# A change to a kernel

A Trainium2 kernel in raw Bass. Each change is traced through the code before it is run; then its result is given, and at the end why.

## The inputs

From the reference program:

~~~python
D_MODEL = 2048
BATCH = 1
SEQ = 256
DEPTH = 2
CHUNK = 64
EPS = 1e-6
RET_HEADS = 8
RET_DK = 128
RET_DV = 128
RET_QK_WIDTH = RET_HEADS * RET_DK
RET_WIDTH = RET_HEADS * RET_DV
LRU_WIDTH = D_MODEL // 2
LRU_BLOCKS = 8
LRU_BW = LRU_WIDTH // LRU_BLOCKS
CONV_WIDTH = 4
LRU_C = 8.0
HYB_IN = 2 * RET_QK_WIDTH + 2 * RET_WIDTH + 2 * LRU_WIDTH
HYB_OUT = RET_WIDTH + LRU_WIDTH
ROPE_BASE = 10000.0
ATT_HEADS = 32
ATT_KV = 4
ATT_GROUP = ATT_HEADS // ATT_KV
ATT_HD = 64
ATT_QKV = (ATT_HEADS + 2 * ATT_KV) * ATT_HD
WINDOW = 128
WIN_CHUNKS = WINDOW // CHUNK
FF = 4 * D_MODEL
N_EVEN = (DEPTH + 1) // 2
N_ODD = DEPTH // 2
kernel_name = 'hybrid_retention_rglru_swa_sink_trunk'
_drawn_inputs = setup_inputs
def setup_inputs(seed: int = 0) -> dict:
    key = jax.random.key(seed)
    ks = jax.random.split(key, 20)
    f32 = jnp.float32
    nrm = lambda k, shape, scale: jax.random.normal(k, shape, f32) * scale
    u = jax.random.uniform(ks[10], (N_EVEN, LRU_WIDTH), f32, 0.9, 0.999)
    a0 = u ** (1.0 / LRU_C)
    lam = jnp.log(a0) - jnp.log1p(-a0)
    return {
        'x': nrm(ks[0], (BATCH, SEQ, D_MODEL), 1.0),
        'norm_mix_w': 1.0 + nrm(ks[1], (DEPTH, D_MODEL), 0.02),
        'norm_mlp_w': 1.0 + nrm(ks[2], (DEPTH, D_MODEL), 0.02),
        'final_norm_w': 1.0 + nrm(ks[3], (D_MODEL,), 0.02),
        'hyb_w_in': nrm(ks[4], (N_EVEN, D_MODEL, HYB_IN), D_MODEL ** -0.5),
        'ret_norm_w': 1.0 + nrm(ks[5], (N_EVEN, RET_WIDTH), 0.02),
        'lru_conv_w': nrm(ks[6], (N_EVEN, CONV_WIDTH, LRU_WIDTH), CONV_WIDTH ** -0.5),
        'lru_conv_b': nrm(ks[7], (N_EVEN, LRU_WIDTH), 0.01),
        'lru_w_a': nrm(ks[8], (N_EVEN, LRU_BLOCKS, LRU_BW, LRU_BW), LRU_BW ** -0.5),
        'lru_b_a': nrm(ks[9], (N_EVEN, LRU_WIDTH), 0.01),
        'lru_w_x': nrm(ks[11], (N_EVEN, LRU_BLOCKS, LRU_BW, LRU_BW), LRU_BW ** -0.5),
        'lru_b_x': nrm(ks[12], (N_EVEN, LRU_WIDTH), 0.01),
        'lru_lambda': lam,
        'hyb_w_out': nrm(ks[13], (N_EVEN, HYB_OUT, D_MODEL), HYB_OUT ** -0.5),
        'attn_w_qkv': nrm(ks[14], (N_ODD, D_MODEL, ATT_QKV), D_MODEL ** -0.5),
        'attn_sinks': nrm(ks[15], (N_ODD, ATT_HEADS), 0.5),
        'attn_w_out': nrm(ks[16], (N_ODD, ATT_HEADS * ATT_HD, D_MODEL), (ATT_HEADS * ATT_HD) ** -0.5),
        'mlp_w_up': nrm(ks[17], (DEPTH, D_MODEL, FF), D_MODEL ** -0.5),
        'mlp_w_down': nrm(ks[18], (DEPTH, FF, D_MODEL), FF ** -0.5),
    }
def setup_inputs(seed=0):
    import zlib
    import numpy as np
    out = dict(_drawn_inputs(seed))
    spreads = {}
    factors = {'norm_mix_w': 2.779,
     'final_norm_w': 8.704,
     'ret_norm_w': 6.304,
     'lru_conv_b': 3.024,
     'lru_b_a': 64.0,
     'lru_b_x': 64.0,
     'attn_sinks': 64.0,
     'norm_mlp_w': 8.0}
    for name, (base, spread) in spreads.items():
        noise = np.random.default_rng([zlib.crc32(name.encode()), seed]).standard_normal(out[name].shape)
        drawn = base * np.exp(spread * noise) if base else spread * noise
        out[name] = __import__('jax').numpy.asarray(drawn.astype(out[name].dtype))
    for name, factor in factors.items():
        out[name] = (out[name] * factor).astype(out[name].dtype)
    return out
~~~

## The kernel

This version passes the check below. Parts that the changes do not touch are left out, as marked.

~~~python
from contextlib import ExitStack
import numpy as np
import concourse.bass as bass
from concourse import mybir
from concourse.alu_op_type import AluOpType as ALU
ACT = mybir.ActivationFunctionType
F32 = mybir.dt.float32
F32R = mybir.dt.float32r
AX_X = mybir.AxisListType.X
P = 128
QUAD = 32
QUADRANTS = P // QUAD
D_MODEL = 2048
SEQ = 256
TT = SEQ // P
KT = D_MODEL // P
NB = 512
COLS = D_MODEL // NB
FF = 4 * D_MODEL
CHUNKS = FF // D_MODEL
CHUNK = 64
EPS = 1e-6
RET_HEADS = 8
RET_DK = 128
HG = NB // RET_DK
LRU_BLOCKS = 8
LG = LRU_BLOCKS // 2
TAPS = 4
LRU_C = 8.0
GELU_2C = 2.0 * float(np.sqrt(2.0 / np.pi))
HD = 64
GROUP = 8
KV = 4
PAIRS = GROUP // 2
SCALE = HD ** -0.5
MASKED = -1e30
DECAY_W = SEQ + P
UNITS = 4
HALVES = 8
RING = 4
AHEAD = 4
MIX_IN = [("xb", 0), ("gate", 0), ("q", 0), ("k", 0), ("v", 0), ("g", 0),
          ("xb", 1), ("gate", 1), ("q", 1), ("k", 1), ("v", 1), ("g", 1)]
MIX_COL = {"q": 0, "k": 2, "v": 4, "g": 6, "xb": 8, "gate": 10}
RESIDUAL = [("res", j) for j in range(COLS)]
def mlp_blocks(last_kind):
    blocks = []
    for c in range(CHUNKS):
        blocks += [("up", j) for j in range(COLS)]
        blocks += [(last_kind if c == CHUNKS - 1 else "down", j) for j in range(COLS)]
    return blocks
BLOCKS = (MIX_IN + RESIDUAL + mlp_blocks("res")
          + [("kv", 0)] + [("aq", g) for g in range(KV)] + RESIDUAL + mlp_blocks("fin"))
NBLK = len(BLOCKS)
MIX_OUT0 = len(MIX_IN)
MLP0 = MIX_OUT0 + COLS
QKV0 = MLP0 + 2 * CHUNKS * COLS
ATT_OUT0 = QKV0 + 1 + KV
MLP1 = ATT_OUT0 + COLS
PERIOD = 2 * COLS
NORM_OF = [0] * MIX_OUT0 + [None] * COLS + [1] * 32 + [2] * (1 + KV) + [None] * COLS + [3] * 32
BY_ACT = {"xb", "gate", "q", "k", "v", "g", "kv", "aq", "up"}
TURNED = {"xb", "gate", "q", "k", "g", "kv", "aq", "up", "res"}
BY_QUADRANT = {"up", "res"}
SPLIT = {"g", "up", "res"}
PLAIN = TURNED - SPLIT
FROM_STAGE = {"xb", "gate", "kv", "aq"}
TURN_AT = {"aq": 0, "q": 4, "k": 4, "g": 4, "xb": 2, "gate": 2, "kv": 2}
QUADRANTS_AT = {"up": {1: 4, 2: 6, 3: 6}, "res": {1: 4, 2: 6, 3: 6}}
STATIONARY_STARTS = ({MIX_OUT0, MLP0, QKV0, ATT_OUT0, MLP1}
                     | {m + PERIOD * c + COLS for m in (MLP0, MLP1) for c in range(CHUNKS)})
WOVEN = ({MIX_OUT0, QKV0, ATT_OUT0}
         | {m + COLS * n for m in (MLP0, MLP1) for n in range(2 * CHUNKS)})
WOVEN_ORDER = ([(0, k) for k in range(6)] + [(1, 0), (1, 1), (0, 6), (0, 7)]
               + [(1, k) for k in range(2, 8)])
def piece(b, k):
    for first in (b, b - 1):
        if first in WOVEN:
            d, h = WOVEN_ORDER[HALVES * (b - first) + k]
            return first + d, h
    return b, k
def late(b):
    return 2 if b in WOVEN else 0
LRU_IN_SLOT = {2: 0, 3: 1, 4: 2, 5: 3, 8: 4, 9: 5, 10: 6, 11: 7}
LRU_BEFORE = {2: 4, 4: 6, 5: 8}
def lru_steps(b, k):
    return [(LRU_IN_SLOT[b - d], d * HALVES + k) for d in (1, 0) if b - d in LRU_IN_SLOT]
ATT_LATE = 1
def total(kinds, each):
    out = [0]
    for kind, _ in BLOCKS:
        out.append(out[-1] + (each if kind in kinds else 0))
    return out
INIT_HALVES = 2 * COLS
N_EVAC_ACT = total(BY_ACT, TT)
N_EVAC_DVE = total({"res", "down", "fin"}, TT)
N_TURNED = total(TURNED, 2)
N_SPLIT = total(SPLIT, 2)
def out_at(kind, b):
    return (max(QUADRANTS_AT[kind]) if kind in BY_QUADRANT else TURN_AT[kind]) + 1 + late(b)
N_SQUARED = total({"up"}, TT)
N_SUMS = total({"res", "fin"}, TT)
class Slot:
    def __init__(self, b, i=None):
        self.b, self.i = b, i
    def plus(self, start, per):
        return start if self.i is None else self.i * per + start
    def halves(self, n):
        return self.plus(self.b * HALVES + n, PERIOD * HALVES)
    def count(self, table, at, more=0):
        x = self.b + at
        per = table[x + PERIOD] - table[x] if self.i is not None else 0
        return self.plus(table[x] + more, per)
def run_slots(engine, body):
    def line(first, last):
        for b in range(first, last):
            body(Slot(b))
    line(0, MLP0 + 1)
    with engine.Fori(0, CHUNKS - 1) as i:
        for b in range(MLP0 + 1, MLP0 + 1 + PERIOD):
            body(Slot(b, i))
    line(MLP0 + 1 + PERIOD * (CHUNKS - 1), MLP1 + 1)
    with engine.Fori(0, CHUNKS - 1) as i:
        for b in range(MLP1 + 1, MLP1 + 1 + PERIOD):
            body(Slot(b, i))
    line(MLP1 + 1 + PERIOD * (CHUNKS - 1), NBLK)
def row_groups(b):
    return [0, 2, 3, 1] if MIX_OUT0 <= b < MIX_OUT0 + COLS else [0, 1, 2, 3]
def rope_table():
    half = RET_DK // 2
    freqs = (np.float32(10000.0) ** (-np.arange(half, dtype=np.float32) / np.float32(half))).astype(np.float32)
    ang = np.arange(SEQ, dtype=np.float32)[:, None] * freqs[None, :]
    return np.concatenate([np.cos(ang), np.sin(ang)], axis=1).astype(np.float32)
def decay_table():
    g = 1.0 - 2.0 ** (-5.0 - np.arange(RET_HEADS))
    l, j = np.arange(SEQ)[:, None], np.arange(SEQ)[None, :]
    sees = (l // CHUNK) <= (j // CHUNK)
    d = np.where(sees[None], g[:, None, None] ** np.abs(j - l)[None], 0.0) * RET_DK ** -0.5
    return np.concatenate([d[:, :P, :], d[:, P:, P:]], axis=2).astype(np.float32)
def build(nc, t):
    ctx = ExitStack()
    with ctx:
        def sb(name, shape, dt=F32):
            return ctx.enter_context(nc.sbuf_tensor(name, shape, dt))
        def sem(name):
            return ctx.enter_context(nc.semaphore(name))
        raw = sb("raw", [P, UNITS, KT // UNITS, NB])
        w_hi = sb("w_hi", [P, RING, 2, NB], F32R)
        w_lo = sb("w_lo", [P, RING, 2, NB], F32R)
        a_hi = sb("a_hi", [P, KT, SEQ], F32R)
        a_lo = sb("a_lo", [P, KT, SEQ], F32R)
# ... lines 152 to 154 left out
        stage = sb("stage", [P, TT, NB])
        turn = sb("turn", [P, TT, NB])
# ... lines 157 to 166 left out
        AREA = 12300
        area = sb("area", [P, AREA])
        place = {"at": 0}
        def take(*shape):
            n = int(np.prod(shape))
            at = place["at"]
            place["at"] = at + n
            assert place["at"] <= AREA, (place["at"], AREA)
            v = area[:, at:at + n]
            if len(shape) == 2:
                v = v.rearrange("p (a b) -> p a b", a=shape[0])
            if len(shape) == 3:
                v = v.rearrange("p (a b c) -> p a b c", a=shape[0], b=shape[1])
            return v
        decay = take(HG, DECAY_W)
        gate_w = take(2, LG, P)
        xb_t = take(LG, TAPS - 1 + SEQ)
        gate_t = take(LG, SEQ)
        q_t = take(HG, SEQ)
        k_t = take(HG, SEQ)
# ... lines 187 to 201 left out
        kk_t = take(KV, SEQ)
        qq_t = take(PAIRS, SEQ)
# ... lines 204 to 214 left out
        acc = ctx.enter_context(nc.psum_tensor("acc", [P, 2, TT, NB], F32))
        bank = ctx.enter_context(nc.psum_tensor("bank", [P, 4, NB], F32))
# ... lines 217 to 229 left out
        evac_act = sem("evac_act")
# ... lines 231 to 234 left out
        turned = sem("turned")
        turned_hi = sem("turned_hi")
        turned_out = sem("turned_out")
# ... lines 238 to 240 left out
        rinv_ready = sem("rinv_ready")
# ... lines 242 to 285 left out
        V_NORM = [0, KT, 2 * KT, 3 * KT]
        V_RET, V_CONV = 4 * KT, 4 * KT + 8
        V_CB, V_BA, V_BX, V_LAM = V_CONV + 32, V_CONV + 40, V_CONV + 48, V_CONV + 56
        def vec(c):
            return vecs[:, c:c + 1]
        def next_norm(b):
            return {MIX_OUT0: 1, MLP0: 2, ATT_OUT0: 3, MLP1: 4}[
                max(s for s in (MIX_OUT0, MLP0, ATT_OUT0, MLP1) if s <= b)]
        def stationary(b):
            from_b = (MIX_OUT0 <= b < MLP0 or ATT_OUT0 <= b < MLP1
                      or BLOCKS[b][0] == "down" or (b >= MLP0 and BLOCKS[b][0] in ("res", "fin")))
            return (b_hi, b_lo) if from_b else (a_hi, a_lo)
        def target(b):
            kind, j = BLOCKS[b]
            if kind == "up":
                return b_hi, b_lo, COLS * j, None
            if kind == "g":
                return b_hi, b_lo, HG * j, V_RET + HG * j
            return a_hi, a_lo, COLS * j, V_NORM[next_norm(b)] + COLS * j
        block = ctx.enter_context(nc.Block())
        @block.sync
        def _(sp):
            x_dram = t["x"].rearrange("a (t p) d -> p (a t) d", p=P)
            sp.dma_start(ident[:, :], t["ident"]).then_inc(ident_loaded, 16)
            def load_x(j):
                sp.dma_start(x[:, :, j * NB:(j + 1) * NB], x_dram[:, :, j * NB:(j + 1) * NB]).then_inc(x_loaded[j], 16)
            def load(slot, view):
                for q in range(UNITS):
                    b, k = piece(slot.b, 2 * q)
                    if slot.b == 0:
                        load_x(q)
                    else:
                        sp.wait_ge(lo_ready, slot.halves(2 * q + 2 - HALVES))
                    sp.dma_start(raw[:, q], view(row_groups(b)[k // 2], b - slot.b)).then_inc(raw_loaded[q], 16)
            def units(w):
                return w.rearrange("(g k p) (c n) -> c g p k n", p=P, k=KT // UNITS, n=NB)
# ... lines 322 to 360 left out
        def _(pool):
            nc.gpsimd.memset(xb_t[:, :, 0:TAPS - 1], 0.0).then_inc(zeroed, 1)
            rows = [("norm_mlp_w", 0, KT), ("norm_mix_w", 1, 2 * KT), ("norm_mlp_w", 1, 3 * KT)]
            for name, layer, r0 in rows:
                pool.dma_start(vec_rows[r0:r0 + KT, 0, :],
                               t[name][layer].rearrange("(k p) -> k p", p=P)).then_inc(vecs_loaded, 16)
            for name, r0, n in (("ret_norm_w", 0, 8), ("lru_conv_w", 8, 32), ("lru_conv_b", 40, 8),
                                ("lru_b_a", 48, 8), ("lru_b_x", 56, 8), ("lru_lambda", 64, 8)):
                src = t[name][0]
                src = src.rearrange("w (k p) -> (w k) p", p=P) if name == "lru_conv_w" else \
                    src.rearrange("(k p) -> k p", p=P)
                pool.dma_start(vec_rows[r0:r0 + n, 1, :], src).then_inc(vecs_loaded, 16)
            pool.dma_start(rope[:, :, :], t["rope"].rearrange("(t p) d -> p t d", p=P)).then_inc(rope_loaded, 16)
            def load_gate_w(half):
                for m, name in enumerate(("lru_w_a", "lru_w_x")):
                    pool.dma_start(gate_w[:, m], t[name][0, half * LG:(half + 1) * LG].rearrange(
                        "n c d -> c n d")).then_inc(gate_w_loaded, 16)
            def load_decay(half):
                pool.dma_start(decay[:, :, :], t["decay"][half * HG:(half + 1) * HG].rearrange(
                    "h p j -> p h j")).then_inc(decay_loaded, 16)
# ... lines 381 to 383 left out
            links = [0]
            def link(ins):
                links[0] += 1
                ins.then_inc(pool_chain, 1)
                pool.wait_ge(pool_chain, links[0])
            for n in range(LRU_BLOCKS):
                if n == LG:
# ... lines 391 to 393 left out
                    load_decay(1)
                pool.wait_ge(turned_out, INIT_HALVES + N_TURNED[1 + 6 * (n // LG) + 1])
                if n > 0:
                    pool.wait_ge(lru_done, n)
                g = gate_t[:, n % LG, :]
                link(nc.gpsimd.tensor_tensor(gel[:, :], g, g, ALU.mult))
                link(nc.gpsimd.tensor_scalar(gel[:, :], gel[:, :], 0.044715, 1.0, ALU.mult, ALU.add))
                nc.gpsimd.tensor_tensor(gel2[:, :], gel[:, :], g, ALU.mult).then_inc(poly_done, 1)
                pool.wait_ge(gelsig_done, n + 1)
                nc.gpsimd.tensor_tensor(gel2[:, :], gel[:, :], g, ALU.mult).then_inc(gelu_done, 1)
            pool.wait_ge(turned_out, INIT_HALVES + N_TURNED[MIX_OUT0])
            pool.dma_start(sink.rearrange("p g h -> p (g h)"), t["attn_sinks"][0].partition_broadcast(P)
                           ).then_inc(late_loaded, 16)
            pool.dma_start(final_w[:, :], t["final_norm_w"].partition_broadcast(P)).then_inc(final_loaded, 16)
        @block.scalar
        def _(act):
            def cut_hi(slot, n):
                d, h = divmod(n, HALVES)
                if slot.b * HALVES + n >= NBLK * HALVES:
                    return
                if h % 2 == 0:
                    act.wait_ge(raw_loaded[h // 2], slot.plus(16 * (slot.b + d + 1), 16 * PERIOD))
                if slot.b * HALVES + n >= RING:
                    act.wait_ge(half_used, slot.halves(n - RING + 1))
                nc.scalar.activation(w_hi[:, h % RING], raw[:, h // 2, 2 * (h % 2):2 * (h % 2) + 2, :],
                                     ACT.Copy).then_inc(hi_ready, 1)
            def turned_parts(hi, kt, scale, n_turned, n_banks, by_quadrant=False):
                act.wait_ge(turned, n_turned)
                src = (turn if by_quadrant else bank)[:, n_banks, :].rearrange("p (k s) -> p k s", k=2)
                if scale is None:
                    nc.scalar.activation(hi[:, kt:kt + 2, :], src, ACT.Copy).then_inc(turned_hi, 1)
                else:
                    nc.scalar.activation(hi[:, kt, :], src[:, 0, :], ACT.Copy, scale=vec(scale))
                    nc.scalar.activation(hi[:, kt + 1, :], src[:, 1, :], ACT.Copy,
                                         scale=vec(scale + 1)).then_inc(turned_hi, 1)
            def square_sums(norm, j):
                for tt in range(TT):
                    if (norm, j, tt) != (0, 0, 0):
                        act.wait_ge(summed, TT * (COLS * norm + j) + tt)
                    nc.scalar.activation(junk[:, :], x[:, tt, j * NB:(j + 1) * NB], ACT.Square,
                                         accum_out=sums[:, norm, tt, j:j + 1]).then_inc(summed, 1)
            def root(norm):
                act.wait_ge(ms_ready, norm + 1)
                nc.scalar.activation(rms[:, norm, :], ms[:, norm, :], ACT.Sqrt).then_inc(rms_ready, 1)
            def leave(slot, kind, j):
                b = slot.b - 1
                act.wait_ge(half_used, slot.halves(late(b)))
                norm = NORM_OF[b]
                act.wait_ge(rinv_ready, norm + 1)
                for tt in range(TT):
                    src = acc[:, b % 2, tt, :]
                    s = rinv[:, norm, tt:tt + 1]
                    if kind == "g":
                        nc.scalar.activation(sig_g[:, tt, :], src, ACT.Sigmoid, scale=s).then_inc(sig_g_done, 1)
                    if kind == "v":
                        ins = nc.scalar.activation(v_tok[:, tt, :], src, ACT.Copy, scale=s)
                    elif kind == "kv":
                        nc.scalar.activation(v_att[:, tt, :], src[:, KV * HD:], ACT.Copy, scale=s)
                        ins = nc.scalar.activation(
                            stage[:, tt, :].rearrange("p (g two d) -> p g two d", g=KV, two=2),
                            src[:, 0:KV * HD].rearrange("p (g d) -> p g d", g=KV).unsqueeze(2)
                            .broadcast_to([P, KV, 2, HD]), ACT.Copy, scale=s)
                    else:
                        ins = nc.scalar.activation(stage[:, tt, :], src, ACT.Relu if kind == "up" else ACT.Copy, scale=s)
                    ins.then_inc(evac_act, 1)
                if kind == "up":
                    for tt in range(TT):
                        act.wait_ge(evac_act, slot.count(N_EVAC_ACT, -1, tt + 1))
                        nc.scalar.activation(stage[:, tt, :], stage[:, tt, :], ACT.Square).then_inc(squared, 1)
            def lru(n, step):
                if step == 5:
                    act.wait_ge(gates_done, n + 1)
                    act.wait_ge(soft_ready, 1)
                    for m, col in enumerate((V_BA, V_BX)):
                        nc.scalar.activation(ri[:, m, :], bank[:, 3, m * SEQ:(m + 1) * SEQ], ACT.Sigmoid,
                                             bias=vec(col + n)).then_inc(sig_done, 1)
                    act.wait_ge(poly_done, n + 1)
                    nc.scalar.activation(gel[:, :], gel2[:, :], ACT.Sigmoid, scale=GELU_2C).then_inc(gelsig_done, 1)
                if step == 6:
                    act.wait_ge(sig_done, 2 * n + 1)
                    nc.scalar.activation(a_lru[:, :], ri[:, 0, :], ACT.Exp,
                                         scale=soft[:, 6, n:n + 1]).then_inc(a_done, 1)
                    nc.scalar.activation(th[:, :], ri[:, 0, :], ACT.Tanh,
                                         scale=soft[:, 7, n:n + 1]).then_inc(th_done, 1)
                if step == 7:
                    act.wait_ge(th_safe, n + 1)
                    nc.scalar.activation(th[:, :], th[:, :], ACT.Sqrt).then_inc(root_done, 1)
                if step == 9:
                    act.wait_ge(lru_done, n + 1)
                    nc.scalar.activation(b_hi[:, 8 + n, :], h_lru[:, :], ACT.Copy).then_inc(lru_hi, 1)
            def retention(half, k):
                if k == 4:
                    act.wait_ge(ret_out, half + 1)
                    for tt in range(TT):
                        nc.scalar.activation(o_tok[:, tt, :], bank[:, tt, :], ACT.Copy).then_inc(ret_evac, 1)
                if k == 6:
                    act.wait_ge(ret_ms_ready, half + 1)
                    nc.scalar.activation(ret_ms[:, :], ret_ms[:, :], ACT.Sqrt).then_inc(ret_rms_ready, 1)
            def attention(g, k):
                for tt in range(TT) if k == 3 else ():
                    n = TT * g + tt
                    act.wait_ge(max_done, n + 1)
                    for h in range(GROUP):
                        s = bank[:, 2 - 2 * tt + h // PAIRS, P * (h % PAIRS):P * (h % PAIRS) + P]
                        nc.scalar.activation(probs[:, tt, h, :], s, ACT.Exp, scale=SCALE,
                                             bias=neg_m[:, tt, h:h + 1], accum_out=den[:, tt, h:h + 1])
                    nc.scalar.activation(den_s[:, tt, :], den_s[:, tt, :], ACT.Exp).then_inc(exp_done, 1)
                for tt in range(TT) if k == 6 + ATT_LATE else ():
                    act.wait_ge(att_done, TT * g + tt + 1)
                    nc.scalar.activation(b_hi[:, PAIRS * g:PAIRS * (g + 1), tt * P:(tt + 1) * P],
                                         bank[:, 2 - 2 * tt, :].rearrange("p (q s) -> p q s", q=PAIRS),
                                         ACT.Copy).then_inc(att_hi, 1)
            def post(slot, k):
                b = slot.b - 1
                if b < 0:
                    return
                kind, j = BLOCKS[b]
                if k == late(b) and kind in BY_ACT:
                    leave(slot, kind, j)
                if k == 1 + late(b) and kind in ("res", "fin"):
                    act.wait_ge(evac_dve, slot.count(N_EVAC_DVE, 0))
                    square_sums(next_norm(b), j)
                if kind in SPLIT and k == out_at(kind, b):
                    hi, _, kt, scale = target(b)
                    for m in range(2):
                        turned_parts(hi, kt + 2 * m, None if scale is None else scale + 2 * m,
                                     slot.count(N_TURNED, -1, INIT_HALVES + m + 1), m, kind in BY_QUADRANT)
                if k == 4 and kind == "res" and j == COLS - 1:
                    root(next_norm(b))
            act.dma_start(vec_rows[0:KT, 0, :],
                          t["norm_mix_w"][0].rearrange("(k p) -> k p", p=P)).then_inc(norm0_loaded, 16)
            act.wait_ge(vecs_ready, 1)
            def x_parts(j):
                for m in range(2):
                    turned_parts(a_hi, COLS * j + 2 * m, COLS * j + 2 * m, 2 * j + m + 1, 2 * (j % 2) + m)
            for j in range(2):
                x_parts(j)
                cut_hi(Slot(0), 2 * j)
                cut_hi(Slot(0), 2 * j + 1)
            def first_slot(k):
                if k in (0, 2):
                    x_parts(2 + k // 2)
                if 3 <= k < 3 + COLS:
                    square_sums(0, k - 3)
                if k == 7:
                    root(0)
            def body(slot):
                for k in range(HALVES):
                    post(slot, k)
                    b = slot.b
                    if slot.i is None and b == 0:
                        first_slot(k)
                    if slot.i is None and b == 1 and k == 4:
                        act.wait_ge(vecs_ready, 2)
                        act.wait_ge(soft_abs, 1)
                        nc.scalar.activation(soft[:, 1, :], soft[:, 0, :], ACT.Exp, scale=-1.0).then_inc(soft_exp, 1)
                    if slot.i is None and b - 1 >= 0 and b - 1 < NBLK:
                        kind, j = BLOCKS[b - 1]
                        for n, step in lru_steps(b, k):
                            lru(n, step)
                        if kind == "v":
                            retention(j, k)
                        if kind == "aq":
                            attention(j, k)
                    cut_hi(slot, AHEAD + k)
            run_slots(act, body)
            last = slice((COLS - 1) * NB, COLS * NB)
            for tt in range(TT):
                act.wait_ge(evac_dve, N_EVAC_DVE[NBLK - 1] + tt + 1)
                act.wait_ge(summed, N_SUMS[NBLK - 1] + TT * COLS + tt)
                nc.scalar.activation(junk[:, :], x[:, tt, last], ACT.Square,
                                     accum_out=sums[:, 4, tt, COLS - 1:COLS]).then_inc(summed, 1)
                act.wait_ge(ms_ready, 5 + tt)
                nc.scalar.activation(rms[:, 4, tt:tt + 1], ms[:, 4, tt:tt + 1], ACT.Sqrt).then_inc(rms_ready, 1)
                act.wait_ge(rinv_ready, 5 + tt)
                act.wait_ge(weighted, TT * (COLS - 1))
                for j in (0, 2):
                    xs = x[:, tt, j * NB:(j + 1) * NB]
                    nc.scalar.activation(xs, xs, ACT.Copy, scale=rinv[:, 4, tt:tt + 1]).then_inc(y_act, 1)
        @block.vector
        def _(dve):
            links = [0]
            def link(ins):
                links[0] += 1
                ins.then_inc(chain, 1)
                dve.wait_ge(chain, links[0])
            def cut_lo(slot, n):
                h = n % HALVES
                if slot.b * HALVES + n >= NBLK * HALVES:
                    return
                dve.wait_ge(hi_ready, slot.halves(n + 1))
                nc.vector.tensor_tensor(w_lo[:, h % RING], raw[:, h // 2, 2 * (h % 2):2 * (h % 2) + 2, :],
                                        w_hi[:, h % RING].bitcast(F32), ALU.subtract).then_inc(lo_ready, 1)
            def turned_parts(hi, lo, kt, scale, n_split, n_banks, by_quadrant=False):
                dve.wait_ge(turned_hi, n_split)
                src = (turn if by_quadrant else bank)[:, n_banks, :].rearrange("p (k s) -> p k s", k=2)
                if scale is None:
                    nc.vector.tensor_tensor(lo[:, kt:kt + 2, :], src, hi[:, kt:kt + 2, :].bitcast(F32),
                                            ALU.subtract).then_inc(turned_out, 1)
                else:
                    for e in range(2):
                        ins = nc.vector.scalar_tensor_tensor(
                            lo[:, kt + e, :], src[:, e, :], vec(scale + e), hi[:, kt + e, :].bitcast(F32),
                            ALU.mult, ALU.subtract)
                    ins.then_inc(turned_out, 1)
            def mean_square(norm, n_sums):
                dve.wait_ge(summed, n_sums)
                link(nc.vector.tensor_reduce(ms[:, norm, :], sums[:, norm, :, :], AX_X, ALU.add))
                nc.vector.tensor_scalar(ms[:, norm, :], ms[:, norm, :], 1.0 / D_MODEL, EPS,
                                        ALU.mult, ALU.add).then_inc(ms_ready, 1)
            def weigh(j):
                dve.wait_ge(final_loaded, 16)
                for tt in range(TT):
                    dve.wait_ge(summed, N_SUMS[NBLK - COLS + j] + TT * COLS + tt + 1)
                    xs = x[:, tt, j * NB:(j + 1) * NB]
                    nc.vector.tensor_tensor(xs, xs, final_w[:, j * NB:(j + 1) * NB], ALU.mult).then_inc(weighted, 1)
            def inverse(norm):
                dve.wait_ge(rms_ready, norm + 1)
                nc.vector.reciprocal(rinv[:, norm, :], rms[:, norm, :]).then_inc(rinv_ready, 1)
# ... lines 613 to 645 left out
            def lru(n, step):
                xb = xb_t[:, n % LG, :]
                if step == 2:
                    link(nc.vector.tensor_scalar(xc[:, :], xb[:, 0:SEQ], vec(V_CONV + n), vec(V_CB + n),
                                                 ALU.mult, ALU.add))
                    for tap in range(1, TAPS):
# ... lines 652 to 654 left out
                        if tap < TAPS - 1:
                            link(ins)
                    ins.then_inc(conv_done, 1)
                if step == 6:
                    dve.wait_ge(th_done, n + 1)
# ... lines 660 to 676 left out
            def retention(half, k):
# ... lines 678 to 683 left out
                if k == 5:
                    dve.wait_ge(ret_evac, TT * (half + 1))
                    link(nc.vector.tensor_tensor(turn[:, :, :], o_tok[:, :, :], o_tok[:, :, :], ALU.mult))
                    link(nc.vector.tensor_reduce(
                        ret_ms[:, :], turn[:, :, :].rearrange("p t (h d) -> p (t h) d", h=HG), AX_X, ALU.add))
                    nc.vector.tensor_scalar(ret_ms[:, :], ret_ms[:, :], 1.0 / RET_DK, EPS,
                                            ALU.mult, ALU.add).then_inc(ret_ms_ready, 1)
# ... lines 691 to 696 left out
            def attention(g, k):
                def scores(tt):
                    return bank[:, 2 - 2 * tt:4 - 2 * tt, :].rearrange("p e (q s) -> p (e q) s", q=PAIRS)
# ... lines 700 to 703 left out
                if k in (2, 3):
# ... lines 705 to 713 left out
                    nc.vector.tensor_scalar(neg_m[:, tt, :], mx[:, tt, :], -1.0, None,
                                            ALU.mult).then_inc(max_done, 1)
                for tt in range(TT) if k == 3 else ():
                    n = TT * g + tt
                    dve.wait_ge(exp_done, n + 1)
                    link(nc.vector.tensor_tensor(den_i[:, tt, :], den[:, tt, :], den_s[:, tt, :], ALU.add))
                    link(nc.vector.reciprocal(den_i[:, tt, :], den_i[:, tt, :]))
                    nc.vector.tensor_tensor(probs[:, tt], probs[:, tt],
                                            den_i[:, tt, :].unsqueeze(2).broadcast_to([P, GROUP, P]),
                                            ALU.mult).then_inc(probs_ready, 1)
                for tt in range(TT) if k == 4 + ATT_LATE else ():
                    n = TT * g + tt
                    dve.wait_ge(probs_turned, n + 1)
                    nc.vector.tensor_copy(probs_t[:, tt], scores(tt)).then_inc(probs_t_ready, 1)
                for tt in range(TT) if k == 6 + ATT_LATE else ():
                    dve.wait_ge(att_hi, TT * g + tt + 1)
                    to = slice(PAIRS * g, PAIRS * (g + 1)), slice(tt * P, (tt + 1) * P)
                    nc.vector.tensor_tensor(b_lo[:, to[0], to[1]],
                                            bank[:, 2 - 2 * tt, :].rearrange("p (q s) -> p q s", q=PAIRS),
                                            b_hi[:, to[0], to[1]].bitcast(F32), ALU.subtract).then_inc(att_lo, 1)
            def turn_quadrants(slot, k, kind, j):
                at = {tick + late(slot.b - 1): n for tick, n in QUADRANTS_AT[kind].items()}
                if k not in at:
                    return
                if k == min(at):
                    dve.wait_ge(turned_out, slot.count(N_TURNED, -1, INIT_HALVES))
                if k == min(at) and kind == "up":
                    dve.wait_ge(squared, slot.count(N_SQUARED, 0))
                if k == min(at) and kind == "res":
                    dve.wait_ge(evac_dve, slot.count(N_EVAC_DVE, 0))
                src = stage if kind == "up" else x[:, :, j * NB:(j + 1) * NB]
                src = src.rearrange("p t (k f c) -> p t k f c", k=COLS, f=QUADRANTS)
                dst = turn.rearrange("p m (k t a c) -> p t (m k) a c", k=2, t=TT, a=QUADRANTS)
                done = sum(n for tick, n in at.items() if tick < k)
                for n in range(done, done + at[k]):
                    a, f = divmod(n, QUADRANTS)
                    ins = nc.vector.transpose(dst[f * QUAD:(f + 1) * QUAD, :, :, a, :],
                                              src[a * QUAD:(a + 1) * QUAD, :, :, f, :])
                if k == max(at):
                    ins.then_inc(turned, 2)
            def plain_target(kind, j):
                if kind == "xb":
                    return lambda m: xb_t[:, 2 * m:2 * m + 2, TAPS - 1:]
                tile = {"gate": gate_t, "q": q_t, "k": k_t, "kv": kk_t, "aq": qq_t}[kind]
                return lambda m: tile[:, 2 * m:2 * m + 2, :]
            def post(slot, k):
                b = slot.b - 1
                if b < 0:
                    return
                kind, j = BLOCKS[b]
                if k == late(b) and kind in ("res", "down", "fin"):
                    dve.wait_ge(half_used, slot.halves(late(b)))
                    for tt in range(TT):
                        xs = x[:, tt, j * NB:(j + 1) * NB]
                        nc.vector.tensor_tensor(xs, xs, acc[:, b % 2, tt, :], ALU.add).then_inc(evac_dve, 1)
                if k == 1 + late(b):
                    if kind in "qk":
                        dve.wait_ge(rope_loaded, 16)
                        dve.wait_ge(evac_act, slot.count(N_EVAC_ACT, 0))
                        rotate()
                    if kind == "g":
                        for tt in range(TT):
                            dve.wait_ge(evac_act, slot.count(N_EVAC_ACT, -1, tt + 1))
                            link(nc.vector.tensor_tensor(turn[:, tt, :], stage[:, tt, :], sig_g[:, tt, :], ALU.mult))
                            nc.vector.tensor_tensor(turn[:, tt, :], turn[:, tt, :], o_tok[:, tt, :],
                                                    ALU.mult).then_inc(gated, 1)
                    if kind == "kv":
                        dve.wait_ge(evac_act, slot.count(N_EVAC_ACT, 0))
                        nc.vector.memset(v_even[0:CHUNK, 0, :], 0.0)
                        nc.vector.tensor_copy(v_even[CHUNK:P, 0, :], v_att[0:CHUNK, 0, :])
                        nc.vector.tensor_copy(v_even[0:CHUNK, 1, :], v_att[CHUNK:P, 0, :])
                        nc.vector.tensor_copy(v_even[CHUNK:P, 1, :], v_att[0:CHUNK, 1, :]).then_inc(values_ready, 1)
                if kind in BY_QUADRANT:
                    turn_quadrants(slot, k, kind, j)
                if kind in TURNED and k == out_at(kind, b):
                    for m in range(2):
                        if kind in SPLIT:
                            hi, lo, kt, scale = target(b)
                            turned_parts(hi, lo, kt + 2 * m, None if scale is None else scale + 2 * m,
                                         slot.count(N_SPLIT, -1, INIT_HALVES + m + 1), m, kind in BY_QUADRANT)
                        elif kind in PLAIN:
                            dve.wait_ge(turned, slot.count(N_TURNED, -1, INIT_HALVES + m + 1))
                            nc.vector.tensor_copy(plain_target(kind, j)(m),
                                                  bank[:, m, :].rearrange("p (k s) -> p k s", k=2)
                                                  ).then_inc(turned_out, 1)
                if k == 3 + late(b) and kind == "fin" and j < COLS - 1:
                    weigh(j)
                if k == 3 and kind == "res" and j == COLS - 1:
                    mean_square(next_norm(b), slot.count(N_SUMS, 0, TT * COLS))
                if k == 5 and kind == "res" and j == COLS - 1:
                    inverse(next_norm(b))
            dve.wait_ge(vecs_turned, 1)
            nc.vector.tensor_copy(vecs[:, 0:KT], bank[:, 3, 0:KT]).then_inc(vecs_ready, 1)
            dve.wait_ge(vecs_ready, 1)
            def x_parts(j):
                for m in range(2):
                    turned_parts(a_hi, a_lo, COLS * j + 2 * m, COLS * j + 2 * m, 2 * j + m + 1, 2 * (j % 2) + m)
            for j in range(2):
                x_parts(j)
                cut_lo(Slot(0), 2 * j)
                cut_lo(Slot(0), 2 * j + 1)
            def first_slot(k):
                if k in (0, 2):
                    x_parts(2 + k // 2)
                if k == 5:
                    dve.wait_ge(vecs_turned, 2)
                    nc.vector.tensor_copy(vecs[:, KT:136], bank[:, 2, KT:136]).then_inc(vecs_ready, 1)
                if k == 7:
                    mean_square(0, TT * COLS)
            def body(slot):
                for k in range(HALVES):
# ... lines 825 to 834 left out
                    if slot.i is None and b - 1 >= 0 and b - 1 < NBLK:
                        kind, j = BLOCKS[b - 1]
                        if kind == "v":
                            retention(j, k)
                        for n, step in lru_steps(b, k):
                            lru(n, step)
                        if kind == "aq":
                            attention(j, k)
                    cut_lo(slot, AHEAD + k)
            run_slots(dve, body)
            last = slice((COLS - 1) * NB, COLS * NB)
            for tt in range(TT):
                r = rinv[:, 4, tt:tt + 1]
# ... lines 848 to 862 left out
        def _(pe):
            def products(slot, k):
# ... lines 865 to 867 left out
                for e in range(2):
# ... lines 869 to 871 left out
                    for tt in range(TT):
# ... lines 873 to 876 left out
                        ins = nc.tensor.matmul(a, xl, wh, start=False, stop=last)
                ins.then_inc(half_used, 1)
            def last_products(slot):
                b = slot.b
                for tt in range(TT):
                    for k in range(HALVES - RING, HALVES):
                        if tt == 0:
                            pe.wait_ge(lo_ready, slot.halves(k + 1))
                        for e in range(2):
# ... lines 886 to 892 left out
                            ins = nc.tensor.matmul(a, xl, wh, start=False, stop=last)
                    ins.then_inc(tile_done, 1)
            def turn_block(src, banks):
                for m in range(2):
                    for e in range(2):
                        for tt in range(TT):
                            c = (2 * m + e) * P
                            ins = nc.tensor.transpose(
                                bank[:, banks + m, e * SEQ + tt * P:e * SEQ + (tt + 1) * P],
                                src[:, tt, c:c + P], ident[:, :])
                    ins.then_inc(turned, 1)
            def post(slot):
                b = slot.b - 1
                kind, j = BLOCKS[b]
                if kind not in TURNED - BY_QUADRANT:
                    return
                if kind in FROM_STAGE:
                    pe.wait_ge(evac_act, slot.count(N_EVAC_ACT, 0))
                    src = stage
                elif kind in "qk":
                    pe.wait_ge(rotated, {("q", 0): 1, ("k", 0): 2, ("q", 1): 3, ("k", 1): 4}[(kind, j)])
                    src = turn
                else:
                    pe.wait_ge(gated, TT * (j + 1))
                    pe.wait_ge(ret_evac, TT * (j + 1))
                    src = turn
                if kind == "aq" and j > 0:
                    pe.wait_ge(att_lo, TT * j)
                pe.wait_ge(turned_out, slot.count(N_TURNED, -1, INIT_HALVES))
                turn_block(src, 0)
            def lru_gates(n):
                pe.wait_ge(conv_done, n + 1)
                pe.wait_ge(gate_w_loaded, 32 * (n // LG + 1))
                if n > 0:
                    pe.wait_ge(sig_done, 2 * n)
                if n >= LG - 1:
                    pe.wait_ge(ret_decayed, HG * (1 if n < LRU_BLOCKS - 1 else 2))
                nc.tensor.matmul(bank[:, 3, 0:SEQ], gate_w[:, 0, n % LG, :], xc[:, :], start=True, stop=True)
                nc.tensor.matmul(bank[:, 3, SEQ:2 * SEQ], gate_w[:, 1, n % LG, :], xc[:, :],
                                 start=True, stop=True).then_inc(gates_done, 1)
            def ret_score(half, h):
                if h == 0:
                    pe.wait_ge(turned_out, INIT_HALVES + N_TURNED[4 + 6 * half])
                    pe.wait_ge(sig_done, 2 * (LG * (half + 1) - 1))
                if h >= 2:
                    pe.wait_ge(ret_decayed, HG * half + h - 1)
                s = bank[:, 2 + h % 2, :]
                nc.tensor.matmul(s[:, 0:SEQ], k_t[:, h, 0:P], q_t[:, h, :], start=True, stop=True)
                nc.tensor.matmul(s[:, SEQ:DECAY_W], k_t[:, h, P:], q_t[:, h, P:], start=True,
                                 stop=True).then_inc(ret_scores, 1)
            def ret_value(half, h):
                if h == 0:
                    pe.wait_ge(evac_act, N_EVAC_ACT[5 + 6 * half])
                pe.wait_ge(ret_decayed, HG * half + h + 1)
                p = p_ret[:, h % 2, :]
                c = slice(h * P, (h + 1) * P)
                nc.tensor.matmul(bank[:, 0, c], p[:, 0:P], v_tok[:, 0, c], start=True, stop=True)
                nc.tensor.matmul(bank[:, 1, c], p[:, P:2 * P], v_tok[:, 0, c], start=True, stop=False)
                ins = nc.tensor.matmul(bank[:, 1, c], p[:, 2 * P:], v_tok[:, 1, c], start=False, stop=True)
                if h == HG - 1:
                    ins.then_inc(ret_out, 1)
            def retention(half, k):
                for what, h in {1: [(ret_score, 0), (ret_score, 1)],
                                2: [(ret_value, 0), (ret_score, 2), (ret_value, 1), (ret_score, 3)],
                                3: [(ret_value, 2), (ret_value, 3)]}.get(k, []):
                    what(half, h)
            def att_scores(g, tt):
                if tt == 0:
                    pe.wait_ge(masked, g + 1)
                    if g > 0:
                        pe.wait_ge(att_lo, TT * g)
                    pe.wait_ge(turned_out, INIT_HALVES + N_TURNED[QKV0 + 2 + g])
                for q in range(PAIRS):
                    for e in range(2):
                        for n in (2 * tt, 2 * tt + 1):
# ... lines 968 to 970 left out
                            ins = nc.tensor.matmul(
# ... lines 972 to 974 left out
                                kk_t[rows, g, first:first + width], start=True, stop=True)
                ins.then_inc(scores_done, 1)
            def att_turn(g, tt):
                pe.wait_ge(probs_ready, TT * g + tt + 1)
                for h in range(GROUP):
                    ins = nc.tensor.transpose(
                        bank[:, 2 - 2 * tt + h // PAIRS, P * (h % PAIRS):P * (h % PAIRS) + P],
                        probs[:, tt, h, :], ident[:, :])
                ins.then_inc(probs_turned, 1)
            def att_value(g, tt):
                pe.wait_ge(values_ready, 1)
                pe.wait_ge(probs_t_ready, TT * g + tt + 1)
                o = bank[:, 2 - 2 * tt, :].rearrange("p (q s) -> p q s", q=PAIRS)
                for n in (2 * tt, 2 * tt + 1):
                    v = v_att[:, tt, :] if n % 2 else v_even[:, n // 2, :]
                    qs = slice((n % 2) * CHUNK, (n % 2 + 1) * CHUNK)
                    for e in range(2):
                        ins = nc.tensor.matmul(
                            o[e * HD:(e + 1) * HD, :, qs], v[:, g * HD:(g + 1) * HD],
                            probs_t[:, tt, PAIRS * e:PAIRS * (e + 1), qs], start=True, stop=True)
                ins.then_inc(att_done, 1)
            def attention(g, k):
                for what, tt in {1: [(att_scores, 0)], 2: [(att_scores, 1)],
                                 4 + ATT_LATE: [(att_turn, 0), (att_turn, 1)],
                                 5 + ATT_LATE: [(att_value, 0), (att_value, 1)]}.get(k, []):
                    what(g, tt)
# ... lines 1001 to 1008 left out
            def body(slot):
                b = slot.b
                if b >= 2:
                    if BLOCKS[b - 2][0] in BY_ACT:
                        pe.wait_ge(evac_act, slot.count(N_EVAC_ACT, -1))
                    else:
                        pe.wait_ge(evac_dve, slot.count(N_EVAC_DVE, -1))
                if b in STATIONARY_STARTS:
                    pe.wait_ge(turned_out, slot.count(N_TURNED, -1, INIT_HALVES))
                for k in range(HALVES):
                    if b == 0:
                        pe.wait_ge(turned_out, k + 1)
                    if b == MIX_OUT0 and k in LRU_BEFORE:
                        pe.wait_ge(lru_lo, LRU_BEFORE[k])
# ... lines 1023 to 1026 left out
                    if b in WOVEN and k == HALVES - 2:
                        if BLOCKS[b - 1][0] in BY_ACT:
                            pe.wait_ge(evac_act, slot.count(N_EVAC_ACT, 0))
                        else:
                            pe.wait_ge(evac_dve, slot.count(N_EVAC_DVE, 0))
                    if b - 1 in STATIONARY_STARTS and k == 0:
                        pe.wait_ge(turned_out, slot.count(N_TURNED, -1, INIT_HALVES))
                    if b < NBLK - 1 or k < HALVES - RING:
                        products(slot, k)
                    elif k == HALVES - RING:
                        last_products(slot)
                    if b == 0 and k == 5:
                        pe.wait_ge(vecs_loaded, 144)
                        pe.wait_ge(turned_out, INIT_HALVES)
                        nc.tensor.transpose(bank[:, 2, 0:4 * KT], vec_rows[0:4 * KT, 0, :], ident[0:4 * KT, 0:4 * KT])
                        nc.tensor.transpose(bank[:, 2, 4 * KT:136], vec_rows[0:72, 1, :],
                                            ident[0:72, 0:72]).then_inc(vecs_turned, 1)
                    if b == 0 and k in (1, 3):
                        j = 2 + k // 2
                        pe.wait_ge(x_loaded[j], 16)
                        pe.wait_ge(turned_out, 2 * (j - 1))
                        turn_block(x[:, :, j * NB:(j + 1) * NB], 2 * (j % 2))
                    if b > 0:
# ... lines 1050 to 1060 left out
_INS = ["x", "norm_mix_w", "norm_mlp_w", "final_norm_w", "hyb_w_in", "ret_norm_w", "lru_conv_w", "lru_conv_b",
        "lru_w_a", "lru_b_a", "lru_w_x", "lru_b_x", "lru_lambda", "hyb_w_out", "attn_w_qkv", "attn_sinks",
        "attn_w_out", "mlp_w_up", "mlp_w_down"]
def kernel(**inputs):
# ... lines 1065 to 1070 left out
    for name, a in given.items():
        arrays[f"in_{name}"] = a
        tensors[name] = nc.dram_tensor(f"in_{name}", a.shape, mybir.dt.from_np(a.dtype), kind="ExternalInput").ap()
    tensors["out"] = nc.dram_tensor("out_y", (1, SEQ, D_MODEL), F32, kind="ExternalOutput").ap()
# ... lines 1075 to 1078 left out
~~~

## The check

Each version is built for the chip and then run in the instruction-level simulator with its race detector on. The run must end, and the outputs must be finite and agree with the reference within bounds. A version can fail by a data race, a semaphore race, a deadlock, NaN or inf, wrong values, a read of memory that it has not written, or a refusal by the build. The simulator fills memory that was never written with NaN and refuses most reads of bytes that still belong to an earlier tile. The race detector takes semaphore waits and drains, with what follows from them, as order. Queue order serves between TensorE's matmuls and transposes, except in the row-tile case below; on another engine it does not order a compute instruction's write after an earlier compute instruction's read, whatever the distance. It also counts as data races, when nothing orders them, two engines on one PSUM bank and 32-partition quadrant, reads included; two matmuls from different row tiles of one tiling mode into one bank and quadrant; and two Pool instructions in which different Q7 cores both read or both write the same 16 partitions, the cores being counted from each operand's start partition. A wait on an engine's compute instruction covers its earlier compute instructions. Most reads of SBUF or PSUM bytes last written under another tensor's name are refused, padding included.

## Change 1, to the kernel above

~~~diff
--- before.py
+++ after.py
@@ -61,12 +61,13 @@
 NORM_OF = [0] * MIX_OUT0 + [None] * COLS + [1] * 32 + [2] * (1 + KV) + [None] * COLS + [3] * 32
 BY_ACT = {"xb", "gate", "q", "k", "v", "g", "kv", "aq", "up"}
 TURNED = {"xb", "gate", "q", "k", "g", "kv", "aq", "up", "res"}
-BY_QUADRANT = {"up", "res"}
+DIRECT = {"xb", "gate", "kv"}
+BY_QUADRANT = {"up", "res"} | DIRECT
 SPLIT = {"g", "up", "res"}
-PLAIN = TURNED - SPLIT
-FROM_STAGE = {"xb", "gate", "kv", "aq"}
-TURN_AT = {"aq": 0, "q": 4, "k": 4, "g": 4, "xb": 2, "gate": 2, "kv": 2}
-QUADRANTS_AT = {"up": {1: 4, 2: 6, 3: 6}, "res": {1: 4, 2: 6, 3: 6}}
+PLAIN = TURNED - SPLIT - DIRECT
+FROM_STAGE = {"aq"}
+TURN_AT = {"aq": 0, "q": 4, "k": 4, "g": 4}
+QUADRANTS_AT = {kind: {1: 4, 2: 6, 3: 6} for kind in BY_QUADRANT}
 STATIONARY_STARTS = ({MIX_OUT0, MLP0, QKV0, ATT_OUT0, MLP1}
                      | {m + PERIOD * c + COLS for m in (MLP0, MLP1) for c in range(CHUNKS)})
 WOVEN = ({MIX_OUT0, QKV0, ATT_OUT0}
@@ -95,6 +96,7 @@
 N_EVAC_ACT = total(BY_ACT, TT)
 N_EVAC_DVE = total({"res", "down", "fin"}, TT)
 N_TURNED = total(TURNED, 2)
+N_MOVED = total(TURNED - DIRECT, 2)
 N_SPLIT = total(SPLIT, 2)
 def out_at(kind, b):
     return (max(QUADRANTS_AT[kind]) if kind in BY_QUADRANT else TURN_AT[kind]) + 1 + late(b)
@@ -517,7 +519,7 @@
                     hi, _, kt, scale = target(b)
                     for m in range(2):
                         turned_parts(hi, kt + 2 * m, None if scale is None else scale + 2 * m,
-                                     slot.count(N_TURNED, -1, INIT_HALVES + m + 1), m, kind in BY_QUADRANT)
+                                     slot.count(N_MOVED, -1, INIT_HALVES + m + 1), m, kind in BY_QUADRANT)
                 if k == 4 and kind == "res" and j == COLS - 1:
                     root(next_norm(b))
             act.dma_start(vec_rows[0:KT, 0, :],
@@ -741,20 +743,24 @@
                     dve.wait_ge(squared, slot.count(N_SQUARED, 0))
                 if k == min(at) and kind == "res":
                     dve.wait_ge(evac_dve, slot.count(N_EVAC_DVE, 0))
-                src = stage if kind == "up" else x[:, :, j * NB:(j + 1) * NB]
+                if k == min(at) and kind in DIRECT:
+                    dve.wait_ge(evac_act, slot.count(N_EVAC_ACT, 0))
+                src = x[:, :, j * NB:(j + 1) * NB] if kind == "res" else stage
                 src = src.rearrange("p t (k f c) -> p t k f c", k=COLS, f=QUADRANTS)
-                dst = turn.rearrange("p m (k t a c) -> p t (m k) a c", k=2, t=TT, a=QUADRANTS)
+                if kind in DIRECT:
+                    tile = {"xb": xb_t[:, :, TAPS - 1:], "gate": gate_t, "kv": kk_t}[kind]
+                    dst = tile.rearrange("p k (t a c) -> p t k a c", t=TT, a=QUADRANTS)
+                else:
+                    dst = turn.rearrange("p m (k t a c) -> p t (m k) a c", k=2, t=TT, a=QUADRANTS)
                 done = sum(n for tick, n in at.items() if tick < k)
                 for n in range(done, done + at[k]):
                     a, f = divmod(n, QUADRANTS)
                     ins = nc.vector.transpose(dst[f * QUAD:(f + 1) * QUAD, :, :, a, :],
                                               src[a * QUAD:(a + 1) * QUAD, :, :, f, :])
                 if k == max(at):
-                    ins.then_inc(turned, 2)
+                    ins.then_inc(turned_out if kind in DIRECT else turned, 2)
             def plain_target(kind, j):
-                if kind == "xb":
-                    return lambda m: xb_t[:, 2 * m:2 * m + 2, TAPS - 1:]
-                tile = {"gate": gate_t, "q": q_t, "k": k_t, "kv": kk_t, "aq": qq_t}[kind]
+                tile = {"q": q_t, "k": k_t, "aq": qq_t}[kind]
                 return lambda m: tile[:, 2 * m:2 * m + 2, :]
             def post(slot, k):
                 b = slot.b - 1
@@ -792,7 +798,7 @@
                             turned_parts(hi, lo, kt + 2 * m, None if scale is None else scale + 2 * m,
                                          slot.count(N_SPLIT, -1, INIT_HALVES + m + 1), m, kind in BY_QUADRANT)
                         elif kind in PLAIN:
-                            dve.wait_ge(turned, slot.count(N_TURNED, -1, INIT_HALVES + m + 1))
+                            dve.wait_ge(turned, slot.count(N_MOVED, -1, INIT_HALVES + m + 1))
                             nc.vector.tensor_copy(plain_target(kind, j)(m),
                                                   bank[:, m, :].rearrange("p (k s) -> p k s", k=2)
                                                   ).then_inc(turned_out, 1)
~~~

### Trace

1. The diff in order.
   - Constants: `DIRECT = {"xb","gate","kv"}` joins `BY_QUADRANT` and leaves `PLAIN`, `FROM_STAGE` and `TURN_AT`. `QUADRANTS_AT` gives every such kind ticks 1, 2, 3 with 4, 6, 6 transposes.
   - `N_MOVED` is a new table of the kinds that still increment `turned`.
   - ACT `post`: the wait on `turned` uses `N_MOVED`.
   - `turn_quadrants`: new wait on `evac_act`. The source is `stage`, the destination is `xb_t`, `gate_t` or `kk_t`, and the increment goes to `turned_out` by 2.
   - `plain_target`: three kinds dropped.
   - DVE `post`: the plain wait on `turned` uses `N_MOVED`.
   - Consequence: PE `post` returns early for xb, gate and kv. Its `evac_act` wait, its read of `stage` and its writes to banks 0 and 1 go. The DVE copies out of PSUM go too.

2. Does `turned` still count right? The initial x parts give 8. Then q, k, g and aq give 2 each through PE `turn_block`, and up and res give 2 through `turn_quadrants`. `N_MOVED` counts these and skips xb, gate, kv. For q at b=2, slot 3, the waits are `8 + N_MOVED[2] + m + 1` = 9 and 10, and PE brings the value to 10. In the MLP loops no DIRECT kind occurs, so the step per trip is unchanged. These counts agree.

3. Does `turned_out` still count right? Formerly there were two +1 increments, now one +2 on the last transpose. Pool's first wait is `8 + N_TURNED[2]` = 12, reached after xb (10) and gate (12). In `post`, `kind in TURNED and k == out_at` is entered for xb, but it is neither in `SPLIT` nor in `PLAIN`, so nothing is counted twice. This closes.

4. Are the indices right? The source is column `128k + 32f + c`, and the slice `[a rows, t, k, f, :]` is a 32 x 2 x 4 x 32 operand. The destination of `p k (t a c) -> p t k a c` has 2*4*32 = 256 = SEQ, and the slice `[f rows, t, k, a, :]` is also 32 x 2 x 4 x 32. Element (token t*128+32a+r, channel 128k+32f+c) lands on partition 32f+c, tile k, column t*128+32a+r, which is the transpose. For `xb_t` the columns start at 3, leaving Pool's zeroed columns alone. The Trainium skill's VectorE page says that this engine transposes 32x32 blocks only, and the 16 (a, f) pairs supply the rest. Both operands are fp32 in SBUF. Legal and correct.

5. Can the new wait at slot 1, k=1 deadlock? DVE waits `evac_act` >= 2. ACT's `leave` for xb is at slot 1, k=0, and needs `half_used` >= 8 and `rinv_ready` >= 1. The call `inverse(0)` is in left-out lines. Its place can be bounded: DVE's `cut_lo(slot 1, 4)` at k=0 waits `hi_ready` >= 13. ACT reaches only 12 cuts before that `leave`. So in the passing code `inverse(0)` must come before that `cut_lo`, hence before k=1. No deadlock there. For kv the new wait is at k=3 and `leave` at k=2, and the same `evac_act` wait already stood at k=1+late=3.

6. Is `xb_t` or `gate_t` overwritten early? xb 1 (block 6) is written from slot 7, k=1. The last conv read of the first group is LRU 3, step 2, at slot 5, k=2, with linked work and weight cuts between. The conv of LRU 0 reads at slot 2, k=2, while its transposes end at slot 1, k=3. The preceding `cut_lo` at slot 2, k=1 waits `hi_ready` >= 22, whose ACT cut waited `half_used` >= 18. That product needs `lo_ready` from slot 1, k=5, so the transposes are complete. Gate 1 is written from slot 8, and `lru_done` for LRU 3 belongs to earlier slots. Some lines of `lru` are left out, and nothing printed contradicts the order.

7. Who now protects `stage` against the next ACT write? Formerly PE read `stage` inside the slot, and ACT's `act.wait_ge(half_used, slot.halves(late(b)))` covered that read through PE's later products. Now DVE reads it. The only route from DVE to ACT is `lo_ready` -> product -> `half_used`; the waits inside `products` are partly left out, and the most they need is their own half.
   - xb at block 0: transposes at slot 1, k=1..3. After k=3, `cut_lo(slot, 7)` brings `lo_ready` to 16. ACT's `leave` for gate at slot 2 waits `half_used` >= 16, whose last product needs `lo_ready` 16. The transposes stand before that cut on DVE, so it closes exactly.
   - Gate at block 7: slot 8, k=3, `lo_ready` 72. The next `leave`, at slot 9, waits 72. Closed too.

8. Does the same hold for kv? MLP0 = 16 and QKV0 = 48. Block 48 is in `WOVEN`, so `late(48)` = 2. In slot 49 the transposes run at k=3 (4), k=4 (6) and k=5 (6). After k=3, `cut_lo` brings `lo_ready` to 49*8+8 = 400. After k=5 it is 402.
   Block 49 is aq 0, not woven, so `late(49)` = 0. Its `leave` is at slot 50, k=0, and waits `half_used` >= 400. The 400th product is slot 49, k=7, needing `lo_ready` 400, which precedes the 12 transposes of k=4 and k=5. ACT then writes both halves of `stage` with `ACT.Copy`, while DVE may still be reading `stage` for kv.

9. Could another wait order them?
   - ACT in slot 49 after `leave`: `cut_hi` at n=11 waits `half_used` >= 400 at most, and n=10 waits `raw_loaded[1]`, whose load waited `lo_ready` >= 396.
   - `rinv_ready` >= 3 was met long before.
   - PE in slot 49: `evac_act` or `evac_dve` for earlier blocks, and `turned_out` for `N_TURNED[48]`, which excludes kv. At slot 50 start it waits `evac_act` for kv, an ACT count.
   - PE's first waits that include kv, `turned_out` in `post` and `att_scores` for aq 0, belong to slot 50, after product 400. PE's `post(aq)` also needs aq's own evacuation first.
   - kv is not in `SPLIT`, so ACT does not wait on DVE as it does for up through `turned`.
   - `values_ready` is awaited by PE in `att_value` only.
   No printed line orders ACT's write after DVE's late reads.

10. Weighing. Counts, shapes and the first DIRECT blocks hold, the latter with no slack: DVE's tick 3 is the last covered. Only kv, shifted two ticks by `late`, falls outside. The conflict is a write after a read on two engines over the same bytes of `stage`, at slots 49 and 50. The detector goes by waits, so the missing edge should be reported before values could go wrong. A left-out PE wait on kv's `turned_out` in slot 49 could be a rescue, and nothing printed suggests one. The forecast is a data race.

Verdict before the run: it fails with a data race (chance of passing: 8 in 100).

### Result

The version failed with a data race.

~~~text
RaceCondition: Single-core race (core 0)
WRITE(stage) without proper synchronization with prior op READ(stage) which is DVE instruction #1168, but this WRITE is only synchronized with DVE instructions through #1167.
Prior Instruction I-4879 : DVE StreamTranspose out=[dt.float32@area_set+32:[[12300, 32], [128, 2], [256, 4], [1, 32]]] in=[dt.float32@stage_set+32768:[[1024, 32], [128, 8], [1, 32]]] 
Current Instruction I-2337 : ACT Activation wait:S[rinv_ready]>=3 out=[dt.float32@stage_set:[[1024, 128], [1, 512]]] in=[dt.float32@acc_set+1024:[[2048, 128], [1, 512]], 0, dt.float32@rinv_set+4:[[10, 128], [1, 1]], 0] func=ActivationFunctionType.Copy  update:S[evac_act]++1
~~~

## Trying a fix

Step 8 found this fault. The message's ACT write, reading `acc_set+1024` with `rinv_ready` >= 3, is `leave` of block 49 (aq 0). Its DVE read #1168, at `stage_set+32768`, is kv's fifth transpose, first of tick 4. ACT needs a wait on kv's `turned_out`.

~~~diff
--- before.py
+++ after.py
@@ -441,4 +441,6 @@
                 b = slot.b - 1
                 act.wait_ge(half_used, slot.halves(late(b)))
+                if kind == "aq" and j == 0:
+                    act.wait_ge(turned_out, slot.count(N_TURNED, -1, INIT_HALVES))
                 norm = NORM_OF[b]
                 act.wait_ge(rinv_ready, norm + 1)
~~~

At slot 50 the wait asks for `8 + N_TURNED[49]`, which kv's last transpose supplies at slot 49, k=5, so all 16 reads of `stage` precede both ACT writes. DVE gets there using cuts that ACT issued in slot 49, so no cycle arises. Later aq blocks are read by PE as before, and xb and gate are covered by `half_used`. A fault in left-out lines after slot 50 remains the main, small risk. Chance of passing: 91 in 100.

The patched version passed the check.

The run confirms that the wait for kv's last transpose orders the reads of `stage` before both writes of aq 0, and that no further fault follows in the simulator; the patched version was not run on a chip. The patch cures the fault and keeps the whole change, giving up only the unsafe overlap. A PE wait on the same count before product 400 could serve as well.

## Why change 1 failed

A wait on an engine's compute instruction covers its earlier compute instructions, by the check's rule, so `half_used` frees `stage` only for reads that DVE made before the weight cut behind that product. Before the change PE read `stage` in `turn_block`, and `half_used` covered those reads, likely because the left-out call of PE's `post` precedes that product. On a chip the hazard is real: the Trainium skill's architecture page says engines run in parallel and unsynchronised access to one memory is a hazard. Whether timing would expose it is not run.

The trace in hindsight. Step 8 decided it, and step 9 closed the alternatives. The 400, 402 and 12 transposes of step 8 recount correctly.

Step 7 is false in "The only route from DVE to ACT is `lo_ready` -> product -> `half_used`": ACT also waits `raw_loaded`, whose load waits `lo_ready`, besides `ms_ready` and `rinv_ready`. Step 9 tests the first and last of these, and the finding stands.

Steps 7 and 8 rest on a `lo_ready` wait in the left-out part of `products`, step 5 partly on left-out `inverse(0)`, and step 6 on left-out parts of `lru`. The result settles the doubt about a rescuing PE wait in slot 49: there was none. The patched version adds its wait for aq 0 alone, so its pass bears out step 7's finding that xb and gate were already covered.

To carry over. When reads of a shared buffer move from one engine to another, recheck the semaphore that frees the buffer for the next writer. Count it for every block against the wait of the next writer; the tightest is the block whose reads end latest against that wait, here kv with `late` = 2 before a block with `late` = 0.
